# A change to a kernel

A Trainium2 kernel in Tile. Each change is traced through the code before it is run; then its result is given, and at the end why.

## The inputs

From the reference program:

~~~python
D_MODEL = 1024
BATCH = 1
SEQ = 256
DEPTH = 2
CHUNK = 64
Q_BLOCK = 128
HEAD_DIM = 64
N_HEADS_FOX = 6
N_HEADS_SB = 5
N_HEADS_DSA = 5
W_FOX = N_HEADS_FOX * HEAD_DIM
W_SB = N_HEADS_SB * HEAD_DIM
W_DSA = N_HEADS_DSA * HEAD_DIM
KV_LATENT = 128
N_IDX_HEADS = 4
IDX_DIM = 64
TOPK_MAX = 256
ROPE_THETA = 500000.0
ROPE_DIM = HEAD_DIM // 4
D_FF = 2816
N_BRANCH = 3
EPS = 1e-6
D_IN = 3 * W_FOX + N_HEADS_FOX + 3 * W_SB + W_DSA + KV_LATENT + N_IDX_HEADS * IDX_DIM + IDX_DIM + N_IDX_HEADS + N_BRANCH * D_MODEL
SWA_Q_HEADS = 8
SWA_KV_HEADS = 2
SWA_WINDOW = 128
MOBA_HEADS = 8
MOBA_BLOCK = 256
MOBA_TOPK = 3
MOBA_Q_CHUNK = 32
D_FF_2 = 4 * D_MODEL
ROPE_THETA_2 = 10000.0
NORM_EPS = 1e-6
NEG_INF = -1e30
SWA_Q_W = SWA_Q_HEADS * HEAD_DIM
SWA_KV_W = SWA_KV_HEADS * HEAD_DIM
MOBA_W = MOBA_HEADS * HEAD_DIM
IN_SPLITS = [SWA_Q_W, SWA_KV_W, SWA_KV_W, MOBA_W, MOBA_W, MOBA_W, D_MODEL, D_MODEL]
IN_W = int(sum(IN_SPLITS))
_drawn_inputs = setup_inputs
def setup_inputs(seed=0):
    out = dict(first_inputs(seed))
    for name, value in second_inputs(seed + 1).items():
        if name != "x":
            out[name + "_2"] = value
    return out
def setup_inputs(seed=0):
    import zlib
    import numpy as np
    out = dict(_drawn_inputs(seed))
    spreads = {}
    factors = {'g_kv_latent': 7.096,
     'g_idx_k': 3.031,
     'g_ffn2': 4.048,
     'g_final': 2.805,
     'rms_mix_2': 8.0,
     'q_norm_swa_2': 8.0,
     'k_norm_swa_2': 8.0,
     'q_norm_moba_2': 8.0,
     'k_norm_moba_2': 8.0,
     'swa_sinks_2': 8.0}
    for name, (base, spread) in spreads.items():
        noise = np.random.default_rng([zlib.crc32(name.encode()), seed]).standard_normal(out[name].shape)
        drawn = base * np.exp(spread * noise) if base else spread * noise
        out[name] = __import__('jax').numpy.asarray(drawn.astype(out[name].dtype))
    for name, factor in factors.items():
        out[name] = (out[name] * factor).astype(out[name].dtype)
    return out
~~~

## The kernel

This version passes the check below. Parts that the changes do not touch are left out, as marked.

~~~python
from contextlib import ExitStack
import concourse.bass as bass
import concourse.tile as tile
from concourse import mybir
from concourse._compat import with_exitstack
F32 = mybir.dt.float32
F32R = mybir.dt.float32r
BF16 = mybir.dt.bfloat16
I32 = mybir.dt.int32
AF = mybir.ActivationFunctionType
ALU = mybir.AluOpType
AX = mybir.AxisListType
PSUM = bass.MemoryType.PSUM
D = 1024
DFF = 2816
DFF2 = 4096
EPS = 1e-6
NEG = -1e30
BLOCKED = -3.0e38
TAKEN = -3.4e38
MAGIC = 12582912.0
NBUF = 7
LEAD = 3
SKEW = 4
JOB_GAP = 2
PREP_WAIT = 3
PI = 3.1415925
TWO_PI = (6.28125, 0.0019350051879882812, 3.0199159819567e-07)
COLS = {}
# ... lines 30 to 40 left out
NCOLS = _n
@with_exitstack
def tile_kernel(ctx: ExitStack, tc: tile.TileContext, a, out, stages=99):
    nc = tc.nc
    V, S, T, G = nc.vector, nc.scalar, nc.tensor, nc.gpsimd
    def pool(name, bufs, **kw):
        return ctx.enter_context(tc.tile_pool(name=name, bufs=bufs, **kw))
    const = pool("const", 1)
    rawp = pool("rawp", 3)
    hip = pool("hip", NBUF)
    lop = pool("lop", NBUF)
    adap = pool("adap", 2)
    s4p = pool("s4p", 17)
    s2p = pool("s2p", 16)
    small = pool("small", 6)
    mmp = pool("mmp", 3, space=PSUM)
    trp = pool("trp", 5, space=PSUM)
    ctx.enter_context(tc.manual_schedule())
    def slab4(shape, dt=F32):
        return s4p.tile(shape, dt, name="s4", tag="s4")
    def slab2(shape, dt=F32):
        return s2p.tile(shape, dt, name="s2", tag="s2")
    def bank():
        return trp.tile([128, 512], F32, name="tr")
    def row(name, l, n):
        ap = a[name]
        return bass.AP(tensor=ap.tensor, offset=ap.offset + l * ap.shape[-1], ap=[[0, 128], [1, n]])
    def bc(ap, shape):
        return ap.to_broadcast(shape)
    def tk(t):
        return slice(t * 128, (t + 1) * 128)
    x = [const.tile([128, D], F32, name=f"x{t}") for t in range(2)]
    ident = const.tile([128, 128], F32, name="ident")
    cols = const.tile([128, NCOLS], F32, name="cols")
    tri = const.tile([128, 512], F32, name="tri")
    ones = const.tile([128, 128], F32, name="ones")
    nhalf = const.tile([128, 8], F32, name="nhalf")
    identb = const.tile([128, 128], BF16, name="identb")
    masks = const.tile([128, 3, 128], BF16, name="masks")
    rope1 = const.tile([128, 2, 2, 16], F32, name="rope1")
    sin2 = const.tile([128, 2, 2, 32], F32, name="sin2")
    modc = [const.tile([128, 48], F32, name=f"modc{l}") for l in range(2)]
    csil = const.tile([128, 8], F32, name="csil")
    rowb = const.tile([128, 2, 96], F32, name="rowb")
    CAUSAL, STRICT_T, PREV = 0, 1, 2
    def gcol(name, l):
        c = COLS[name, l]
        return cols[:, c:c + 8]
    def setup_late():
        mk = slab2([128, 3, 128])
        nc.sync.dma_start(out=tri, in_=a["tri"])
        nc.sync.dma_start(out=mk, in_=a["masks"])
        nc.sync.dma_start(out=rope1, in_=a["rope1"])
        pi = small.tile([128, 2], I32, name="pi")
        pf = small.tile([128, 2], F32, name="pf")
        inv = small.tile([128, 32], F32, name="inv")
        nc.sync.dma_start(out=pi, in_=a["pos"])
        nc.sync.dma_start(out=inv, in_=bass.AP(tensor=a["inv"].tensor, offset=a["inv"].offset, ap=[[0, 128], [1, 32]]))
        for l in range(2):
            nc.sync.dma_start(out=rowb[:, l, 0:6], in_=row("b_forget", l, 6))
            nc.sync.dma_start(out=rowb[:, l, 8:16], in_=row("swa_sinks_2", l, 8))
            nc.sync.dma_start(out=rowb[:, l, 32:96], in_=row("g_idx_k", l, 64))
        yield 4
        V.tensor_copy(masks, mk)
        V.tensor_copy(identb, ident)
        for l in range(2):
            V.tensor_scalar(rowb[:, l, 16:24], rowb[:, l, 8:16], -1.0, None, op0=ALU.mult)
        S.activation(csil, cols[:, COLS["c_2"]:COLS["c_2"] + 8], AF.Silu)
        V.tensor_copy(pf, pi)
        w = slab2([128, 3, 2, 32])
        ang, n, nh = w[:, 0], w[:, 1], w[:, 2]
        for t in range(2):
            V.tensor_scalar(ang[:, t], inv, pf[:, t:t + 1], None, op0=ALU.mult)
        for first in (True, False):
            V.tensor_scalar(n, ang, 0.15915494309189535, MAGIC, op0=ALU.mult, op1=ALU.add)
            V.tensor_scalar(n, n, -MAGIC, None, op0=ALU.add)
# ... lines 117 to 125 left out
        V.tensor_scalar(nh, ang, 1.5707963267948966, None, op0=ALU.add)
        V.tensor_scalar(n, nh, PI, -6.283185307179586, op0=ALU.is_gt, op1=ALU.mult)
        V.tensor_add(nh, nh, n)
        V.tensor_scalar(nh, nh, PI, -PI, op0=ALU.min, op1=ALU.max)
        V.tensor_scalar(ang, ang, PI, -PI, op0=ALU.min, op1=ALU.max)
        S.activation(sin2[:, :, 0], nh, AF.Sin)
        S.activation(sin2[:, :, 1], ang, AF.Sin)
        spawn(launcher())
        spawn(chores())
    chains = []
    jobs = []
    def spawn(gen):
        chains.append([0, gen])
    def step():
        for c in list(chains):
            if c[0] > 1:
                c[0] -= 1
                continue
            try:
                c[0] = next(c[1]) or 1
            except StopIteration:
                chains.remove(c)
    def launcher():
        while True:
            if jobs and jobs[0][0]():
                spawn(jobs.pop(0)[1]())
                yield JOB_GAP
            else:
                yield 1
    def split(hi, lo, src):
        S.activation(hi, src, AF.Copy)
        V.tensor_sub(lo, src, hi.bitcast(F32))
    def transposes(src, n=128):
        pt = trp.tile([128, 4, 128], F32, name="tr")
        for i, s in enumerate(src):
            T.transpose(pt[:n, i, :], s, ident)
        return pt
    def chunks(src, k):
        return [src[:, i * 128:(i + 1) * 128] for i in range(k)]
    class HT:
        def __init__(self):
            self.q, self.done = {}, set()
        def tile(self, i):
            if i not in self.q:
                self.q[i] = (slab4([128, 4, 256], F32R), slab4([128, 4, 256], F32R))
            return self.q[i]
        def put(self, i, t, src, n=4, p=128):
            h, l = self.tile(i)
            split(h[:p, :n, tk(t)], l[:p, :n, tk(t)], src)
            self.mark(i, t)
        def mark(self, i, t):
            self.done.add((i, t))
        def ready(self, kc, t):
            return (kc // 4, t) in self.done
        def get(self, kc, t, p):
            h, l = self.q[kc // 4]
            return h[:p, kc % 4, tk(t)], l[:p, kc % 4, tk(t)]
    class Block:
        def __init__(self, ap, K, n0, n, h, after, skew=False):
            self.ap, self.K, self.n0, self.n, self.h, self.after, self.skew = ap, K, n0, n, h, after, skew
            self.ps = {}
            self.rows = [min(128, K - k) for k in range(0, K, 128)]
    plan = []
    class Prep:
        def __init__(self, kind, A=None, sh=None, gB=None, filler=None):
            self.kind, self.A, self.sh, self.gB, self.filler = kind, A, sh, gB, filler
            self.hT = HT()
            w = const.tile([128, 2, 8], F32, name=f"prep{len(preps)}")
            preps.append(self)
            self.ms = w
            self.r = [w[:, t, 4:5] for t in range(2)]
        def half(self, t, nh):
# ... lines 198 to 200 left out
            S.activation(junk, xs, AF.Square, scale=1.0 / 32, accum_out=ms[:, nh:nh + 1])
            if self.kind == "final":
                gB = self.gB[nh]
                V.tensor_tensor(xs, xs, gB, op=ALU.mult)
                S.activation(junk, xs, AF.Square, scale=1.0 / 32, accum_out=ms[:, 2 + nh:3 + nh])
            if nh == 1:
                V.tensor_scalar(ms[:, 0:1], ms[:, 0:1], ms[:, 1:2], EPS, op0=ALU.add, op1=ALU.add)
                G.tensor_tensor(self.r[t], ms[:, 0:1], nhalf[:, 0:1], op=ALU.pow)
            if self.kind == 1:
                yield 2
                self.put(t, nh, xs)
                return
            if nh == 0:
                return
            rr = self.r[t]
            if self.kind == "final":
                rr = ms[:, 5:6]
                V.tensor_scalar(ms[:, 2:3], ms[:, 2:3], ms[:, 3:4], None, op0=ALU.add)
                V.tensor_scalar(ms[:, 2:3], ms[:, 2:3], self.r[t], self.r[t], op0=ALU.mult, op1=ALU.mult)
# ... lines 220 to 225 left out
            yield PREP_WAIT
            if self.filler and t == 0:
                self.filler()
            for i in range(2):
                self.put(t, i, xr[i])
            if self.kind == "final":
                for i in range(2):
                    xs = x[t][:, i * 512:(i + 1) * 512]
                    V.tensor_scalar(xs, xs, self.r[t], None, op0=ALU.mult)
        def put(self, t, nh, src):
            pt = transposes(chunks(src, 4))
            tmp = slab2([128, 4, 128])
            A = self.A[:, nh * 4:nh * 4 + 4]
            if self.kind == 1:
                V.tensor_tensor(tmp, pt, bc(A[:, :, None], [128, 4, 128]), op=ALU.mult)
            else:
                sh = self.sh[:, nh * 4:nh * 4 + 4]
                for i in range(4):
                    V.tensor_scalar(tmp[:, i], pt[:, i], A[:, i:i + 1], sh[:, i:i + 1], op0=ALU.mult, op1=ALU.add)
            self.hT.put(nh, t, tmp)
    preps = []
    def chores():
        for l in range(2):
            w = a["w_ada_2"][l].rearrange("(p k) n -> p k n", k=8)
            for s in range(12):
                acc = slab2([128, 512])
                for kq in range(4):
                    raw = adap.tile([128, 2, 512], F32, name="adaw")
                    nc.sync.dma_start(out=raw, in_=w[:, kq * 2:kq * 2 + 2, s * 512:(s + 1) * 512])
                    yield 6
                    for k in range(2):
                        c = csil[:, kq * 2 + k:kq * 2 + k + 1]
                        if kq == 0 and k == 0:
                            V.tensor_scalar(acc, raw[:, 0], c, None, op0=ALU.mult)
                        else:
                            V.scalar_tensor_tensor(acc, raw[:, k], c, acc, op0=ALU.mult, op1=ALU.add)
                yield 2
                ps = bank()
                for i in range(4):
                    T.matmul(ps[:, i:i + 1], acc[:, i * 128:(i + 1) * 128], ones[:, 0:1], start=True, stop=True)
                m = modc[l][:, s * 4:s * 4 + 4]
                b = COLS["b_ada_2", l] + s * 4
                V.tensor_tensor(m, ps[:, 0:4], cols[:, b:b + 4], op=ALU.add)
                v, h = divmod(s, 2)
                if v in (1, 4):
                    g = COLS["rms_mix_2" if v == 1 else "rms_mlp_2", l] + h * 4
                    V.scalar_tensor_tensor(m, m, 1.0, cols[:, g:g + 4], op0=ALU.add, op1=ALU.mult)
                mod_done.add((l, s))
                yield 1
    mod_done = set()
    def gate_row(dst, l, v):
        for h in range(2):
            ps = bank()
            for i in range(4):
                c = v * 8 + h * 4 + i
                T.matmul(ps[:, i * 128:(i + 1) * 128], bc(modc[l][:, c:c + 1], [128, 128]), ident, start=True, stop=True)
            g = slab2([128, 512])
            S.activation(g, ps, AF.Copy)
            dst.append(g)
    def plan_ffn(l, prep, w_gu, w_down, nxt, skew=False):
        aT = HT()
        for j in range(6):
            n = min(512, DFF - j * 512)
            sg = {}
            def silu(t, ps, n=n, sg=sg):
                sg[t] = slab2([128, 512])
                S.activation(sg[t][:, :n], ps[:, :n], AF.Silu, scale=prep.r[t])
                yield
            def mul(t, ps, n=n, sg=sg, j=j):
                act = slab2([128, 512])
                V.scalar_tensor_tensor(act[:, :n], ps[:, :n], prep.r[t], sg.pop(t)[:, :n], op0=ALU.mult, op1=ALU.mult)
                yield 3
                pt = transposes(chunks(act, n // 128))
                aT.put(j, t, pt[:, :n // 128], n // 128)
            plan.append(Block(w_gu[l], D, j * 512, n, prep.hT, silu, skew=skew and j == 0))
            plan.append(Block(w_gu[l], D, DFF + j * 512, n, prep.hT, mul))
        for nh in range(2):
            def add(t, ps, nh=nh):
                xs = x[t][:, nh * 512:(nh + 1) * 512]
                V.scalar_tensor_tensor(xs, ps, 0.5, xs, op0=ALU.mult, op1=ALU.add)
                yield from nxt.half(t, nh)
            plan.append(Block(w_down[l], DFF, nh * 512, 512, aT, add))
    TS = ((0, 128), (128, 256))
    def softmax_head(qT, kT, masked, scale, deliver, sink=None):
# ... lines 310 to 315 left out
        st = small.tile([128, 8], F32, name="st")
# ... lines 317 to 326 left out
        P = slab2([128, 384])
# ... lines 328 to 340 left out
        PT = slab2([128, 384])
# ... lines 342 to 344 left out
    class Pairs(HT):
        def __init__(self, heads):
            super().__init__()
            self.n, self.ps, self.got = heads, {}, 0
        def ready(self, kc, t):
            return self.got == self.n
        def put_head(self, h, PT, v0, v1):
            if h // 2 not in self.ps:
                self.ps[h // 2] = bank()
            ps = self.ps[h // 2]
            o = (h % 2) * 64
            T.matmul(ps[o:o + 64, 0:256], v0, PT[:, 0:256], start=True, stop=False)
            T.matmul(ps[o:o + 64, 128:256], v1, PT[:, 256:384], start=False, stop=True)
            if h % 2 or h == self.n - 1:
                p = o + 64
                hi, lo = self.tile(0)
                split(hi[:p, h // 2], lo[:p, h // 2], ps[:p, 0:256])
            self.got += 1
    def plan_mixer(l, prep, nxt):
        w = a["w_in"][l]
        hT, r = prep.hT, prep.r
        F = {}
        flags = set()
        def rope(v, t, heads):
            s = slab2([128, 2, 6, 16])
            z = v[:, :, 0:16]
            for cs in range(2):
                V.tensor_tensor(s[:, cs, :heads], z, bc(rope1[:, t, cs, None, :], [128, heads, 16]), op=ALU.mult)
            V.tensor_sub(v[:, :, 0:8], s[:, 0, :heads, 0:8], s[:, 1, :heads, 8:16])
            V.tensor_add(v[:, :, 8:16], s[:, 0, :heads, 8:16], s[:, 1, :heads, 0:8])
        def idx(t, ps):
            if t == 0:
                F["iT"] = slab4([128, 4, 256])
                F["wi"] = const.tile([128, 2, 8], F32, name=f"wi{l}")
                F["wkv"] = const.tile([128, 128], F32, name=f"wkv{l}")
# ... lines 380 to 382 left out
            I = slab2([128, 512])
# ... lines 384 to 399 left out
            S.activation(iT[:, 0:3, tk(t)], pt[:, 1:4], AF.Copy)
            flags.add(("idx", t))
            if t == 1:
                spawn(index_scores())
        def index_scores():
            yield 1
            iT = F["iT"]
            acc = slab2([128, 384])
            for h in range(4):
                o = (h % 2) * 64
                sp = bank()
                for t, (c0, wd) in enumerate(TS):
                    T.matmul(sp[:, c0:c0 + wd], iT[o:o + 64, h // 2, tk(t)], iT[o:o + 64, 2, 0:wd], start=True, stop=True)
                if h:
                    rl = slab2([128, 384])
                    S.activation(rl, sp[:, 0:384], AF.Relu)
                for t, (c0, wd) in enumerate(TS):
                    A, c = acc[:, c0:c0 + wd], F["wi"][:, t, h:h + 1]
                    if h == 0:
                        V.tensor_scalar(A, sp[:, c0:c0 + wd], 0.0, c, op0=ALU.max, op1=ALU.mult)
                    else:
                        V.scalar_tensor_tensor(A, rl[:, c0:c0 + wd], c, A, op0=ALU.mult, op1=ALU.add)
                yield 1
            for t, (c0, wd) in enumerate(TS):
                V.memset(acc[0:64, c0 + wd - 64:c0 + wd], BLOCKED)
            for _ in range(8):
                for t, (c0, wd) in enumerate(TS):
                    m8 = small.tile([128, 8], F32, name="m8")
                    V.max(out=m8, in_=acc[:, c0:c0 + wd])
                    V.match_replace(out=acc[:, c0:c0 + wd], in_to_replace=m8, in_values=acc[:, c0:c0 + wd], imm_value=TAKEN)
                yield 1
            F["sel"] = slab2([128, 384], BF16)
            V.tensor_scalar(F["sel"], acc, -3.2e38, NEG, op0=ALU.is_gt, op1=ALU.mult)
            flags.add("sel")
        plan.append(Block(w, D, 2438, 452, hT, idx))
        yc = Pairs(5)
        def qc(t, ps):
            Q = slab2([128, 512])
            S.activation(Q[:, 0:320], ps[:, 0:320], AF.Copy, scale=r[t])
            while ("idx", t) not in flags:
                yield 1
            if t == 0:
                F["qcT"] = slab4([128, 4, 256])
                F["vc"] = slab2([128, 2, 64])
            kv = bank()
            T.matmul(kv[:, 0:128], F["iT"][:, 3, tk(t)], F["wkv"], start=True, stop=True)
            rk = F["wi"][:, t, 6:7]
            S.activation(Q[:, 320:384], kv[:, 0:64], AF.Copy, scale=rk)
            S.activation(F["vc"][:, t], kv[:, 64:128], AF.Copy, scale=rk)
            yield 1
            rope(Q[:, 0:384].rearrange("p (h d) -> p h d", d=64), t, 6)
            V.tensor_copy(Q[:, 384:448], Q[:, 320:384])
            V.tensor_copy(Q[:, 448:512], Q[:, 320:384])
            yield 3
            pt = transposes(chunks(Q, 4))
            S.activation(F["qcT"][:, :, tk(t)], pt, AF.Copy)
            flags.add(("qc", t))
        plan.append(Block(w, D, 2118, 320, hT, qc))
        def dsa_head(h):
            o = (h % 2) * 64
            sel, vc, qcT = F["sel"], F["vc"], F["qcT"]
            return softmax_head(qcT[o:o + 64, h // 2], qcT[o:o + 64, 3],
                                [(0, 0, 128, sel[:, 0:128]), (1, 0, 256, sel[:, 128:384])], 0.125,
                                lambda PT: yc.put_head(h, PT, vc[:, 0], vc[:, 1]))
        yb = Pairs(5)
        r8 = [prep.ms[:, t, 6:7] for t in range(2)]
        def sb_side(name, scale):
            def f(t, ps):
                if t == 0:
                    F[name] = slab4([128, 4, 256])
                z = slab2([128, 320])
                if name == "qb":
                    V.tensor_scalar(r8[t], r[t], 0.125, None, op0=ALU.mult)
                S.activation(z, ps[:, :320], AF.Copy, scale=scale[t])
                yield 3
                pt = transposes(chunks(z, 2))
                T.transpose(pt[:64, 2], z[:, 256:320], ident)
                V.tensor_copy(F[name][:, 0:2, tk(t)], pt[:, 0:2])
                V.tensor_copy(F[name][:64, 2, tk(t)], pt[:64, 2])
                flags.add((name, t))
            return f
        def value(name, n):
            def f(t, ps):
                F[name, t] = slab2([128, 512])
                S.activation(F[name, t][:, :n], ps[:, :n], AF.Copy, scale=r[t])
                flags.add((name, t))
                yield
            return f
        def sb_head(h):
            o = (h % 2) * 64
            q_, k_ = F["qb"][o:o + 64, h // 2], F["kb"][o:o + 64, h // 2]
            z = bank()
            T.matmul(z[:, 0:256], k_[:, 0:128], q_[:, 0:256], start=True, stop=False)
            T.matmul(z[:, 0:128], identb, masks[:, STRICT_T], start=False, stop=False)
            T.matmul(z[:, 256:384], k_[:, 128:256], q_[:, 128:256], start=False, stop=False)
            T.matmul(z[:, 256:384], identb, masks[:, STRICT_T], start=False, stop=True)
            e = slab2([128, 384])
            S.activation(e, z[:, 0:384], AF.Abs)
            S.activation(e, e, AF.Exp, scale=-1.0)
            S.activation(e, e, AF.Ln, bias=1.0)
            yield 2
            V.scalar_tensor_tensor(e, z[:, 0:384], 0.0, e, op0=ALU.max, op1=ALU.add)
            yield 2
            T.matmul(z[:, 0:384], tri[:, 256:384], e, start=False, stop=False, skip_group_check=True)
            T.matmul(z[:, 128:256], tri[:, 384:512], e[:, 256:384], start=False, stop=True, skip_group_check=True)
            at = slab2([128, 384])
            S.activation(at, z[:, 0:384], AF.Exp)
            yield 2
            yb.put_head(h, at, F["vb", 0][:, h * 64:(h + 1) * 64], F["vb", 1][:, h * 64:(h + 1) * 64])
        plan.append(Block(w, D, 1158, 320, hT, sb_side("qb", r8)))
        plan.append(Block(w, D, 1478, 320, hT, sb_side("kb", r)))
        plan.append(Block(w, D, 1798, 320, hT, value("vb", 320)))
        ya = Pairs(6)
        vf = value("va", 390)
        def va(t, ps):
            yield from vf(t, ps)
            if t == 0:
                return
            f = small.tile([128, 2, 6], F32, name="f")
            fa = small.tile([128, 2, 6], F32, name="fa")
            for u in range(2):
                V.tensor_add(f[:, u], F["va", u][:, 384:390], rowb[:, l, 0:6])
            S.activation(fa, f, AF.Abs)
            S.activation(fa, fa, AF.Exp, scale=-1.0)
            S.activation(fa, fa, AF.Ln, bias=1.0)
            V.tensor_scalar(f, f, 0.0, None, op0=ALU.min)
            V.tensor_sub(f, fa, f)
            V.tensor_scalar(f, f, 8.0, None, op0=ALU.mult)
            yield 4
            ps = bank()
            T.matmul(ps[:, 0:6], tri[:, 0:128], f[:, 0], start=True, stop=True)
            T.matmul(ps[:, 8:14], ones, f[:, 0], start=True, stop=False)
            T.matmul(ps[:, 8:14], tri[:, 0:128], f[:, 1], start=False, stop=True)
            F["c8"] = small.tile([128, 2, 8], F32, name="c8")
            V.tensor_copy(F["c8"][:, :, 0:6], ps[:, 0:16].rearrange("p (a b) -> p a b", a=2)[:, :, 0:6])
            flags.add("c8")
        def qa(t, ps):
            if t == 0:
                F["qe"], F["qo"] = slab4([128, 4, 256]), slab4([128, 4, 256])
# ... lines 539 to 547 left out
            V.tensor_copy(F["qo"][64:128, 0:3, tk(t)], pt[64:128, 0:3])
            flags.add(("qa", t))
        def ka(t, ps):
            if t == 0:
                F["ke"], F["ko"] = slab4([128, 4, 256]), slab4([128, 4, 256])
# ... lines 553 to 557 left out
            S.activation(zo[:, :, 64:128], kv[:, :, 1], AF.Copy, scale=r[t])
            while "c8" not in flags:
                yield 1
            c = F["c8"][:, t, 0:6].rearrange("p (h e) -> p h e", e=2)
            V.tensor_copy(ze[:, :, 64:65], c[:, :, 0:1])
            V.tensor_copy(zo[:, :, 0:1], c[:, :, 1:2])
            yield 2
            for z, nm in ((ze, "ke"), (zo, "ko")):
                pt = transposes([z[:, i] for i in range(3)])
                S.activation(F[nm][:, 0:3, tk(t)], pt[:, 0:3], AF.Copy)
            flags.add(("ka", t))
        plan.append(Block(w, D, 768, 390, hT, va))
        plan.append(Block(w, D, 0, 384, hT, qa))
        plan.append(Block(w, D, 384, 384, hT, ka))
        def fox_head(h):
            e = "eo"[h % 2]
            return softmax_head(F["q" + e][:, h // 2], F["k" + e][:, h // 2],
                                [(0, 0, 128, masks[:, CAUSAL]), (1, 128, 128, masks[:, CAUSAL])], 0.125,
                                lambda PT: ya.put_head(h, PT, F["va", 0][:, h * 64:(h + 1) * 64], F["va", 1][:, h * 64:(h + 1) * 64]))
        def have(*names):
            return lambda: all((n, t) in flags for n in names for t in range(2))
        plan.append(lambda: (
            [jobs.append((lambda: "sel" in flags and have("qc")(), lambda h=h: dsa_head(h))) for h in range(5)],
            [jobs.append((have("qb", "kb", "vb"), lambda h=h: sb_head(h))) for h in range(5)],
            [jobs.append((have("qa", "ka", "va"), lambda h=h: fox_head(h))) for h in range(6)]))
        gates, mT = {}, HT()
        def gate(i, nh):
            def f(t, ps):
                gates[i, nh, t] = slab2([128, 512])
                S.activation(gates[i, nh, t], ps, AF.Copy, scale=r[t])
                yield
            plan.append(Block(w, D, 2890 + i * D + nh * 512, 512, hT, f))
        for nh in range(2):
            for i in range(3):
                gate(i, nh)
            plan_merge(nh, ((yc, a["w_up_dsa"][l], 320, 2), (yb, a["w_up_sb"][l], 320, 1), (ya, a["w_up_fox"][l], 384, 0)), gates, mT)
        for nh in range(2):
            def add(t, ps, nh=nh):
                xs = x[t][:, nh * 512:(nh + 1) * 512]
                V.tensor_add(xs, ps, xs)
                yield from nxt.half(t, nh)
            plan.append(Block(a["w_out"][l], D, nh * 512, 512, mT, add))
    def plan_merge(nh, branches, gates, mT):
        mg = {}
        for j, (y, wu, K, i) in enumerate(branches):
            def f(t, ps, i=i, j=j):
                g = gates.pop((i, nh, t))
                S.activation(g, g, AF.Sigmoid)
                V.tensor_tensor(g, ps, g, op=ALU.mult)
                if j:
                    V.tensor_add(mg[t], mg[t], g)
                else:
                    mg[t] = g
                if j == len(branches) - 1:
                    yield 2
                    mT.put(nh, t, transposes(chunks(mg.pop(t), 4)))
                yield
            plan.append(Block(wu, K, nh * 512, 512, y, f))
    def plan_mix2(l, prep, nxt):
        w = a["w_in_2"][l]
        hT = prep.hT
        F = {}
        flags = set()
        NM = ("q_norm_swa_2", "k_norm_swa_2", "q_norm_moba_2", "k_norm_moba_2")
        def tables():
            F["tabs"] = slab4([128, 4, 2, 2, 2, 32])
            gs = slab2([128, 4, 64])
            for i, nm in enumerate(NM):
                nc.sync.dma_start(out=gs[:, i], in_=row(nm, l, 64))
            for i in range(4):
                for t in range(2):
                    for cs in range(2):
                        V.tensor_tensor(F["tabs"][:, i, t, cs], gs[:, i].rearrange("p (a b) -> p a b", a=2),
                                        bc(sin2[:, t, cs, None, :], [128, 2, 32]), op=ALU.mult)
                yield 1
        plan.append(lambda: spawn(tables()))
        def moments(src, heads, dst):
            n = heads * 64
            sq = slab2([128, 512])
            S.activation(sq[:, :n], src, AF.Square, scale=0.125)
            V.tensor_reduce(dst, sq[:, :n].rearrange("p (h d) -> p h d", d=64), axis=AX.X, op=ALU.add)
            V.tensor_scalar(dst, dst, EPS, None, op0=ALU.add)
            G.tensor_tensor(dst, dst, nhalf[:, :heads], op=ALU.pow)
        def rotated(src, heads, t, i, dst):
            s1, s2 = slab2([128, 8, 2, 32]), slab2([128, 8, 2, 32])
            for cs, o in ((0, s1), (1, s2)):
                tab = F["tabs"][:, i, t, cs].rearrange("p a b -> p (a b)")
                V.tensor_tensor(o[:, :heads].rearrange("p h a b -> p h (a b)"), src,
                                bc(tab[:, None, :], [128, heads, 64]), op=ALU.mult)
            V.tensor_sub(dst[:, :, 0], s1[:, :heads, 0], s2[:, :heads, 1])
            V.tensor_add(dst[:, :, 1], s1[:, :heads, 1], s2[:, :heads, 0])
        def q_side(name, i):
            def f(t, ps):
                if t == 0:
                    F[name] = slab4([128, 4, 256])
                    F[name, "r"] = const.tile([128, 2, 2, 8], F32, name=f"{name}r{l}")
                rr = F[name, "r"][:, t]
                moments(ps, 8, rr[:, 0])
                V.tensor_scalar(rr[:, 1], rr[:, 0], -0.125, None, op0=ALU.mult)
                V.tensor_scalar(rr[:, 0], rr[:, 0], 0.125, None, op0=ALU.mult)
                y = slab2([128, 8, 2, 32])
                rotated(ps.rearrange("p (h d) -> p h d", d=64), 8, t, i, y)
                yield 4
                pt = transposes(chunks(y.rearrange("p h a b -> p (h a b)"), 4))
                S.activation(F[name][:, :, tk(t)], pt, AF.Copy)
                flags.add((name, t))
            return f
        def normed(src, heads, t, i, y):
            rr = small.tile([128, 8], F32, name="rr")
            moments(src, heads, rr[:, :heads])
            yield 1
            xn = slab2([128, 8, 64])
            V.tensor_tensor(xn[:, :heads], src.rearrange("p (h d) -> p h d", d=64), bc(rr[:, :heads, None], [128, heads, 64]), op=ALU.mult)
            rotated(xn[:, :heads], heads, t, i, y)
        def ka(t, ps):
            if t == 0:
                F["ka"] = slab4([128, 4, 256])
                F["va"] = slab2([128, 2, 128])
            S.activation(F["va"][:, t], ps[:, 128:256], AF.Copy)
            y = slab2([128, 8, 2, 32])
            yield from normed(ps[:, 0:128], 2, t, 1, y[:, 0:2])
# ... lines 679 to 681 left out
            pt = transposes(chunks(y[:, 4:8].rearrange("p h a b -> p (h a b)"), 2))
            S.activation(F["ka"][:, 0:2, tk(t)], pt[:, 0:2], AF.Copy)
            flags.add(("ka", t))
        def kb(t, ps):
            if t == 0:
                F["kb"] = slab4([128, 4, 256])
            y = slab2([128, 8, 2, 32])
            yield from normed(ps, 8, t, 3, y)
            yield 4
            pt = transposes(chunks(y.rearrange("p h a b -> p (h a b)"), 4))
            S.activation(F["kb"][:, :, tk(t)], pt, AF.Copy)
            flags.add(("kb", t))
        def vb(t, ps):
            F["vb", t] = slab2([128, 512])
            S.activation(F["vb", t], ps, AF.Copy)
            flags.add(("vb", t))
            yield
        ya, yb = Pairs(8), Pairs(8)
        def scales(name, h):
            return lambda t: (F[name, "r"][:, t, 0, h:h + 1], F[name, "r"][:, t, 1, h:h + 1])
        def swa_head(h):
            o, g = (h % 2) * 64, (h // 4) * 64
            return softmax_head(F["qa"][o:o + 64, h // 2], F["ka"][o:o + 64, h // 4],
                                [(0, 0, 128, masks[:, CAUSAL]), (1, 0, 128, masks[:, PREV]), (1, 128, 128, masks[:, CAUSAL])],
                                scales("qa", h), lambda PT: ya.put_head(h, PT, F["va"][:, 0, g:g + 64], F["va"][:, 1, g:g + 64]),
                                sink=(rowb[:, l, 8 + h:9 + h], rowb[:, l, 16 + h:17 + h]))
        def moba_head(h):
            o = (h % 2) * 64
            return softmax_head(F["qb"][o:o + 64, h // 2], F["kb"][o:o + 64, h // 2],
                                [(0, 0, 128, masks[:, CAUSAL]), (1, 128, 128, masks[:, CAUSAL])], scales("qb", h),
                                lambda PT: yb.put_head(h, PT, F["vb", 0][:, h * 64:(h + 1) * 64], F["vb", 1][:, h * 64:(h + 1) * 64]))
        def have(*names):
            return lambda: all((n, t) in flags for n in names for t in range(2))
        plan.append(Block(w, D, 0, 512, hT, q_side("qa", 0), skew=True))
        plan.append(Block(w, D, 512, 256, hT, ka))
        plan.append(Block(w, D, 768, 512, hT, q_side("qb", 2)))
        plan.append(Block(w, D, 1280, 512, hT, kb))
        plan.append(Block(w, D, 1792, 512, hT, vb))
        plan.append(lambda: (
            [jobs.append((have("qa", "ka"), lambda h=h: swa_head(h))) for h in range(8)],
            [jobs.append((have("qb", "kb", "vb"), lambda h=h: moba_head(h))) for h in range(8)]))
        gates, mT, gt = {}, HT(), []
        def gate(i, nh):
            def f(t, ps):
                gates[i, nh, t] = slab2([128, 512])
                S.activation(gates[i, nh, t], ps, AF.Copy)
                yield
            plan.append(Block(w, D, 2304 + i * D + nh * 512, 512, hT, f))
        for i, nh in ((0, 0), (1, 0), (0, 1)):
            gate(i, nh)
        for nh in range(2):
            if nh:
                gate(1, 1)
            plan_merge(nh, ((ya, a["w_o_swa_2"][l], 512, 0), (yb, a["w_o_moba_2"][l], 512, 1)), gates, mT)
        plan.append(lambda: gate_row(gt, l, 2))
        plan_res(a["w_out_2"][l], D, mT, gt, nxt)
    def plan_res(w, K, hT, gt, nxt):
        for nh in range(2):
            def add(t, ps, nh=nh):
                xs = x[t][:, nh * 512:(nh + 1) * 512]
                tmp = slab2([128, 512])
                V.tensor_tensor(tmp, ps, gt[nh], op=ALU.mult)
                V.tensor_add(xs, xs, tmp)
                if nxt is not None:
                    yield from nxt(t, nh)
                yield
            plan.append(Block(w, K, nh * 512, 512, hT, add))
    def plan_mlp2(l, prep, gt, nxt):
        for part in range(2):
            uT = HT()
            for j in range(4):
                def up(t, ps, j=j, uT=uT):
                    u = slab2([128, 512])
                    S.activation(u, ps, AF.Relu)
                    V.tensor_tensor(u, ps, u, op=ALU.mult)
                    yield 3
                    uT.put(j, t, transposes(chunks(u, 4)))
                plan.append(Block(a["w_up_2"][l], D, part * 2048 + j * 512, 512, prep.hT, up, skew=(part == 0 and j == 0)))
            plan_res(a["w_down_2"][l][part * 2048:(part + 1) * 2048], 2048, uT, gt, nxt if part else None)
    p_ffn = [Prep(1, gcol("g_ffn1", 0))]
    seq = 0
    p = p_ffn[0]
    for l in range(2):
# ... lines 765 to 770 left out
        gB = []
        q = Prep(1, gcol("g_ffn1", 1)) if l == 0 else Prep("final", modc[0][:, 8:16], modc[0][:, 0:8], gB=gB)
        if l == 1:
            def load_gB():
                for h in range(2):
                    g = slab2([128, 512])
                    ap = a["g_final"]
                    nc.sync.dma_start(out=g, in_=bass.AP(tensor=ap.tensor, offset=ap.offset + h * 512, ap=[[0, 128], [1, 512]]))
                    gB.append(g)
            plan.append(load_gB)
# ... lines 781 to 783 left out
    def store(t, nh):
        nc.sync.dma_start(out=out[0, tk(t), nh * 512:(nh + 1) * 512], in_=x[t][:, nh * 512:(nh + 1) * 512])
        yield
# ... lines 787 to 789 left out
        plan_mix2(l, p, q.half and (lambda t, nh, q=q: q.half(t, nh)))
        plan.append("stage")
        p = Prep(2, modc[1][:, 8:16], modc[1][:, 0:8]) if l == 0 else None
        plan_mlp2(l, q, gt, store if p is None else (lambda t, nh, p=p: p.half(t, nh)))
# ... lines 794 to 804 left out
    pieces, groups = [], []
# ... lines 806 to 825 left out
    def emit_dma(gi):
        b, gr = groups[gi]
        raw = rawp.tile([128, 4, 512], F32, name="raw")
        full = [k for k in gr if b.rows[k] == 128]
        k0 = gr.start
        if full:
            nc.sync.dma_start(out=raw[:, :len(full), :b.n],
                              in_=b.ap[k0 * 128:(k0 + len(full)) * 128, b.n0:b.n0 + b.n].rearrange("(k p) n -> p k n", p=128))
        for k in gr:
            if b.rows[k] != 128:
                nc.sync.dma_start(out=raw[:b.rows[k], k - k0, :b.n], in_=b.ap[k * 128:k * 128 + b.rows[k], b.n0:b.n0 + b.n])
        raws[gi] = raw
    def emit_split(pi, lo_part):
        bi, gi, ks = pieces[pi]
        b = blocks[bi]
        if not lo_part:
            parts[pi] = (hip.tile([128, 2, 512], F32R, name="whi"), lop.tile([128, 2, 512], F32R, name="wlo"))
        hi, lo = parts[pi]
        o = ks.start - groups[gi][1].start
        m = len(ks)
        if b.rows[ks[-1]] == 128:
            todo = [(128, slice(0, m), slice(o, o + m))]
        else:
            todo = [(b.rows[k], i, o + i) for i, k in enumerate(ks)]
        for pr, d, e in todo:
            h, src = hi[:pr, d, :b.n], raws[gi][:pr, e, :b.n]
            if lo_part:
                V.tensor_sub(lo[:pr, d, :b.n], src, h.bitcast(F32))
            else:
                S.activation(h, src, AF.Copy)
    def splits_to(p):
        nonlocal nh_, nl
        while nl <= p:
            while nh_ <= min(nl + 1, len(pieces) - 1):
                emit_split(nh_, False)
                nh_ += 1
            emit_split(nl, True)
            nl += 1
    nh_ = nl = 0
    nd = 0
    def run_ahead(p):
        nonlocal nd
        last = min(p + LEAD, len(pieces) - 1)
        while nd < len(groups) and nd <= pieces[last][1] + 2:
            emit_dma(nd)
            nd += 1
        return last
    for h in range(2):
        for t in range(2):
            nc.sync.dma_start(out=x[t][:, h * 512:(h + 1) * 512], in_=a["x"][0, tk(t), h * 512:(h + 1) * 512])
        if h == 0:
            nc.sync.dma_start(out=ident, in_=a["ident"])
            nc.sync.dma_start(out=cols, in_=a["cols"])
    V.memset(ones, 1.0)
    V.memset(nhalf, -0.5)
    run_ahead(0)
    p0 = p_ffn[0]
    for h in range(2):
        gens = [p0.half(t, h) for t in range(2)]
        for g in gens:
            next(g)
        for g in gens:
            for _ in g:
                pass
        if h == 0:
            splits_to(0)
    spawn(setup_late())
    for ui, (pi, t) in enumerate(units):
        bi, gi, ks = pieces[pi]
        b = blocks[bi]
        for hk in hooks.pop(bi, []):
            hk()
        last = run_ahead(pi)
        for wait in range(400):
            step()
            if all(b.h.ready(k, t) for k in ks):
                break
        else:
            raise RuntimeError(f"block {bi} never ready")
        splits_to(pi)
        if t not in b.ps:
            b.ps[t] = mmp.tile([128, 512], F32, name="mm")
# ... lines 908 to 925 left out
_NATURAL = ["x", "w_ffn1_gu", "w_ffn1_down", "w_in", "b_forget", "w_kv_up", "g_idx_k", "w_up_fox", "w_up_sb", "w_up_dsa",
# ... lines 927 to 957 left out
def kernel(**inputs):
# ... lines 959 to 962 left out
    for name, v in host_arrays(inputs).items():
        arrays[f"in_{name}_dram"] = v
        aps[name] = nc.dram_tensor(f"in_{name}_dram", v.shape, mybir.dt.from_np(v.dtype), kind="ExternalInput").ap()
    out = nc.dram_tensor("out_0_dram", (1, 256, D), F32, kind="ExternalOutput").ap()
# ... lines 967 to 971 left out
~~~

## The check

Each version is built for the chip and then run in the instruction-level simulator with its race detector on. The run must end, and the outputs must be finite and agree with the reference within bounds. A version can fail by a data race, a semaphore race, a deadlock, NaN or inf, wrong values, a read of memory that it has not written, or a refusal by the build. The simulator fills memory that was never written with NaN and refuses most reads of bytes that still belong to an earlier tile. Tile gives a tile its slot at its first write; tiles of one tag take their slots in the order in which the code first writes them, while other ready work may be reordered; a deadlock over slots is found when the kernel is built. The race detector takes semaphore waits and drains, with what follows from them, as order. Queue order serves between TensorE's matmuls and transposes, except in the row-tile case below; on another engine it does not order a compute instruction's write after an earlier compute instruction's read, whatever the distance. It also counts as data races, when nothing orders them, two engines on one PSUM bank and 32-partition quadrant, reads included; two matmuls from different row tiles of one tiling mode into one bank and quadrant; and two Pool instructions in which different Q7 cores both read or both write the same 16 partitions, the cores being counted from each operand's start partition. A wait on an engine's compute instruction covers its earlier compute instructions. Most reads of SBUF or PSUM bytes last written under another tensor's name are refused, padding included.

## Change 1, to the kernel above

~~~diff
--- before.py
+++ after.py
@@ -49,9 +49,8 @@
     rawp = pool("rawp", 3)
     hip = pool("hip", NBUF)
     lop = pool("lop", NBUF)
-    adap = pool("adap", 2)
     s4p = pool("s4p", 17)
-    s2p = pool("s2p", 16)
+    s2p = pool("s2p", 20)
     small = pool("small", 6)
     mmp = pool("mmp", 3, space=PSUM)
     trp = pool("trp", 5, space=PSUM)
@@ -100,7 +99,7 @@
             nc.sync.dma_start(out=rowb[:, l, 0:6], in_=row("b_forget", l, 6))
             nc.sync.dma_start(out=rowb[:, l, 8:16], in_=row("swa_sinks_2", l, 8))
             nc.sync.dma_start(out=rowb[:, l, 32:96], in_=row("g_idx_k", l, 64))
-        yield 4
+        yield 14
         V.tensor_copy(masks, mk)
         V.tensor_copy(identb, ident)
         for l in range(2):
@@ -147,11 +146,13 @@
                 chains.remove(c)
     def launcher():
         while True:
-            if jobs and jobs[0][0]():
-                spawn(jobs.pop(0)[1]())
-                yield JOB_GAP
-            else:
-                yield 1
+            kind = next((k for k in jobs if k[0]()), None)
+            while kind is not None and kind[2]:
+                spawn(kind[2].pop(0)())
+                yield kind[1]
+            if kind is not None:
+                jobs.remove(kind)
+            yield 1
     def split(hi, lo, src):
         S.activation(hi, src, AF.Copy)
         V.tensor_sub(lo, src, hi.bitcast(F32))
@@ -207,7 +208,7 @@
                 V.tensor_scalar(ms[:, 0:1], ms[:, 0:1], ms[:, 1:2], EPS, op0=ALU.add, op1=ALU.add)
                 G.tensor_tensor(self.r[t], ms[:, 0:1], nhalf[:, 0:1], op=ALU.pow)
             if self.kind == 1:
-                yield 2
+                yield 2 if nh else 6
                 self.put(t, nh, xs)
                 return
             if nh == 0:
@@ -249,17 +250,20 @@
             w = a["w_ada_2"][l].rearrange("(p k) n -> p k n", k=8)
             for s in range(12):
                 acc = slab2([128, 512])
-                for kq in range(4):
-                    raw = adap.tile([128, 2, 512], F32, name="adaw")
-                    nc.sync.dma_start(out=raw, in_=w[:, kq * 2:kq * 2 + 2, s * 512:(s + 1) * 512])
-                    yield 6
-                    for k in range(2):
-                        c = csil[:, kq * 2 + k:kq * 2 + k + 1]
-                        if kq == 0 and k == 0:
-                            V.tensor_scalar(acc, raw[:, 0], c, None, op0=ALU.mult)
+                nxt = None
+                for k in range(9):
+                    raw = nxt
+                    if k < 8:
+                        nxt = slab2([128, 512])
+                        nc.sync.dma_start(out=nxt, in_=w[:, k, s * 512:(s + 1) * 512])
+                    yield 3
+                    if raw is not None:
+                        c = csil[:, k - 1:k]
+                        if k == 1:
+                            V.tensor_scalar(acc, raw, c, None, op0=ALU.mult)
                         else:
-                            V.scalar_tensor_tensor(acc, raw[:, k], c, acc, op0=ALU.mult, op1=ALU.add)
-                yield 2
+                            V.scalar_tensor_tensor(acc, raw, c, acc, op0=ALU.mult, op1=ALU.add)
+                yield 4
                 ps = bank()
                 for i in range(4):
                     T.matmul(ps[:, i:i + 1], acc[:, i * 128:(i + 1) * 128], ones[:, 0:1], start=True, stop=True)
@@ -427,11 +431,10 @@
                     m8 = small.tile([128, 8], F32, name="m8")
                     V.max(out=m8, in_=acc[:, c0:c0 + wd])
                     V.match_replace(out=acc[:, c0:c0 + wd], in_to_replace=m8, in_values=acc[:, c0:c0 + wd], imm_value=TAKEN)
-                yield 1
+                    yield 1
             F["sel"] = slab2([128, 384], BF16)
             V.tensor_scalar(F["sel"], acc, -3.2e38, NEG, op0=ALU.is_gt, op1=ALU.mult)
             flags.add("sel")
-        plan.append(Block(w, D, 2438, 452, hT, idx))
         yc = Pairs(5)
         def qc(t, ps):
             Q = slab2([128, 512])
@@ -454,7 +457,6 @@
             pt = transposes(chunks(Q, 4))
             S.activation(F["qcT"][:, :, tk(t)], pt, AF.Copy)
             flags.add(("qc", t))
-        plan.append(Block(w, D, 2118, 320, hT, qc))
         def dsa_head(h):
             o = (h % 2) * 64
             sel, vc, qcT = F["sel"], F["vc"], F["qcT"]
@@ -506,9 +508,6 @@
             S.activation(at, z[:, 0:384], AF.Exp)
             yield 2
             yb.put_head(h, at, F["vb", 0][:, h * 64:(h + 1) * 64], F["vb", 1][:, h * 64:(h + 1) * 64])
-        plan.append(Block(w, D, 1158, 320, hT, sb_side("qb", r8)))
-        plan.append(Block(w, D, 1478, 320, hT, sb_side("kb", r)))
-        plan.append(Block(w, D, 1798, 320, hT, value("vb", 320)))
         ya = Pairs(6)
         vf = value("va", 390)
         def va(t, ps):
@@ -566,7 +565,12 @@
                 pt = transposes([z[:, i] for i in range(3)])
                 S.activation(F[nm][:, 0:3, tk(t)], pt[:, 0:3], AF.Copy)
             flags.add(("ka", t))
+        plan.append(Block(w, D, 2438, 452, hT, idx))
+        plan.append(Block(w, D, 1798, 320, hT, value("vb", 320)))
+        plan.append(Block(w, D, 2118, 320, hT, qc))
         plan.append(Block(w, D, 768, 390, hT, va))
+        plan.append(Block(w, D, 1158, 320, hT, sb_side("qb", r8)))
+        plan.append(Block(w, D, 1478, 320, hT, sb_side("kb", r)))
         plan.append(Block(w, D, 0, 384, hT, qa))
         plan.append(Block(w, D, 384, 384, hT, ka))
         def fox_head(h):
@@ -577,9 +581,9 @@
         def have(*names):
             return lambda: all((n, t) in flags for n in names for t in range(2))
         plan.append(lambda: (
-            [jobs.append((lambda: "sel" in flags and have("qc")(), lambda h=h: dsa_head(h))) for h in range(5)],
-            [jobs.append((have("qb", "kb", "vb"), lambda h=h: sb_head(h))) for h in range(5)],
-            [jobs.append((have("qa", "ka", "va"), lambda h=h: fox_head(h))) for h in range(6)]))
+            jobs.append((have("qb", "kb", "vb"), 3, [lambda h=h: sb_head(h) for h in range(5)])),
+            jobs.append((have("qa", "ka", "va"), JOB_GAP, [lambda h=h: fox_head(h) for h in range(6)])),
+            jobs.append((lambda: "sel" in flags and have("qc")(), JOB_GAP, [lambda h=h: dsa_head(h) for h in range(5)]))))
         gates, mT = {}, HT()
         def gate(i, nh):
             def f(t, ps):
@@ -589,7 +593,10 @@
             plan.append(Block(w, D, 2890 + i * D + nh * 512, 512, hT, f))
         for nh in range(2):
             for i in range(3):
-                gate(i, nh)
+                if (i, nh) != (0, 1):
+                    gate(i, nh)
+            if nh == 0:
+                gate(0, 1)
             plan_merge(nh, ((yc, a["w_up_dsa"][l], 320, 2), (yb, a["w_up_sb"][l], 320, 1), (ya, a["w_up_fox"][l], 384, 0)), gates, mT)
         for nh in range(2):
             def add(t, ps, nh=nh):
@@ -712,14 +719,9 @@
                                 lambda PT: yb.put_head(h, PT, F["vb", 0][:, h * 64:(h + 1) * 64], F["vb", 1][:, h * 64:(h + 1) * 64]))
         def have(*names):
             return lambda: all((n, t) in flags for n in names for t in range(2))
-        plan.append(Block(w, D, 0, 512, hT, q_side("qa", 0), skew=True))
-        plan.append(Block(w, D, 512, 256, hT, ka))
-        plan.append(Block(w, D, 768, 512, hT, q_side("qb", 2)))
-        plan.append(Block(w, D, 1280, 512, hT, kb))
-        plan.append(Block(w, D, 1792, 512, hT, vb))
-        plan.append(lambda: (
-            [jobs.append((have("qa", "ka"), lambda h=h: swa_head(h))) for h in range(8)],
-            [jobs.append((have("qb", "kb", "vb"), lambda h=h: moba_head(h))) for h in range(8)]))
+        jobs2 = lambda: (
+            jobs.append((have("qa", "ka"), JOB_GAP, [lambda h=h: swa_head(h) for h in range(8)])),
+            jobs.append((have("qb", "kb", "vb"), JOB_GAP, [lambda h=h: moba_head(h) for h in range(8)])))
         gates, mT, gt = {}, HT(), []
         def gate(i, nh):
             def f(t, ps):
@@ -727,11 +729,16 @@
                 S.activation(gates[i, nh, t], ps, AF.Copy)
                 yield
             plan.append(Block(w, D, 2304 + i * D + nh * 512, 512, hT, f))
-        for i, nh in ((0, 0), (1, 0), (0, 1)):
+        plan.append(Block(w, D, 0, 512, hT, q_side("qa", 0), skew=True))
+        plan.append(jobs2)
+        plan.append(Block(w, D, 1792, 512, hT, vb))
+        plan.append(Block(w, D, 512, 256, hT, ka))
+        plan.append(Block(w, D, 768, 512, hT, q_side("qb", 2)))
+        gate(0, 0)
+        plan.append(Block(w, D, 1280, 512, hT, kb))
+        for i, nh in ((1, 0), (0, 1), (1, 1)):
             gate(i, nh)
         for nh in range(2):
-            if nh:
-                gate(1, 1)
             plan_merge(nh, ((ya, a["w_o_swa_2"][l], 512, 0), (yb, a["w_o_moba_2"][l], 512, 1)), gates, mT)
         plan.append(lambda: gate_row(gt, l, 2))
         plan_res(a["w_out_2"][l], D, mT, gt, nxt)
@@ -866,7 +873,7 @@
     def run_ahead(p):
         nonlocal nd
         last = min(p + LEAD, len(pieces) - 1)
-        while nd < len(groups) and nd <= pieces[last][1] + 2:
+        while nd < len(groups) and nd <= pieces[min(nl, len(pieces) - 1)][1] + 2:
             emit_dma(nd)
             nd += 1
         return last
~~~

### Trace

1. Hunks in order.
 - Pools: `adap` removed, `s2p` 16 to 20 slots.
 - `setup_late`: `yield 14`.
 - `launcher`: a job entry is now (ready, gap, list of heads).
 - `half`: kind 1 waits 6 steps when `nh == 0`.
 - `chores`: eight [128,512] loads per `s`, in tag `s2`, through a rotating `nxt`.
 - `index_scores`: a yield after every `match_replace`.
 - `plan_mixer`: block order idx, vb, qc, va, qb, kb, qa, ka. Heads go sb, fox, dsa. Gate (0,1) moves before the first merge.
 - `plan_mix2`: jobs are queued after the qa block; vb moves forward; kb follows gate (0,0); gate (1,1) comes before the merges.
 - `run_ahead`: its bound comes from `nl` instead of `last`.

2. Space. `adaw` took 2 x 2 x 512 x 4 = 8192 bytes per partition. The four new `s2` slots take 4 x 2048 = 8192 bytes. The total is unchanged.

3. `chores`. At k=0, `raw` is None and `nxt` gets column block 0. At k=1, `raw` is block 0 and `nxt` becomes block 1; after the yield, `c = csil[:, 0:1]` starts `acc`. At k=4, `raw` is block 3 with `csil[:, 3:4]`. At k=8 no load is made, and `raw` is block 7 with `csil[:, 7:8]`. All eight products are added once, and `acc` is first written by the k==1 branch. Each raw tile is fully written by its own DMA under its own name. `w[:, k, ...]` is a [128,512] source with contiguous rows, so it is legal on the sync queue.

4. Does `modc` arrive in time? One `s` costs 9 x 3 + 4 + 1 = 32 steps, so 24 of them cost 768 (before: 27 x 24 = 648). `modc[0]` is complete near step 400. The first half has, per layer, about two ffn parts of 12 x 8 + 2 x 22 = 140 units, and a mixer of 64 + 48 + 24 + 16 = 152, if the left-out plan lines hold two ffn calls. That is about 864 units, each with at least one `step()`. `modc[0]` is first needed by the final Prep at the end of that stretch, and `modc[1]` later still. This closes.

5. `setup_late` delayed: `csil` is written before `spawn(chores())`, in the same generator. `masks`, `rowb` and `rope1` serve the mixer, over 100 units later, so 14 steps are harmless. The lines left out there are unaffected.

6. `launcher`. With the first sb entry ready, it spawns head 0, yields 3, and so on until `kind[2]` is empty; then `jobs.remove(kind)` drops that tuple. Could a later entry starve? Each ready list is finite, and `next` scans all entries, so an unready first entry no longer blocks. Every late-bound name carries `h=h`. This closes.

7. `half` with 6 steps. The chain reads x half 0 after the wait. Does anything rewrite that half meanwhile? Its next writer is the next residual block, which needs matmuls whose `ready` demands this very `put` through `self.mark`. The initial loop drains the generators outright. Closed.

8. `index_scores` yields inside the t loop: `acc` is touched by this chain alone, and `m8` is written and read before the yield. `sel` appears after both ranges have all eight passes, before the flag.

9. Mixer order. `qc` still waits on `("idx", t)`, and idx precedes it. `r8` is written in the qb function before its own use. `ka` waits on `c8`, which `va` makes two or more blocks earlier. The gates map holds (0,0),(1,0),(2,0),(0,1), then nh=1 adds (1,1),(2,1); every `gates.pop((i, nh, t))` finds its key.

10. `s2` slots while the mixer heads run, at the end of four gate blocks (32 units): gates 8, chores 3, vc 1, sel 1, making 13. va 2 may remain, giving 15. vb is gone, since sb heads are spawned at 0, 3, ..., 12 and each ends about 6 steps later. Halfway, gates are 4 with va 2, vb 2, vc, sel and chores 3: 13, leaving seven for e/at or P/PT. The head body of `softmax_head` is left out, so its exact overlap is not counted, but the gap of 2 is unchanged.

11. `s4` slots, 17. Mixer: hT 4, qcT, qb, kb, qe, qo, ke, ko 7, yb 2, ya 2 at the sb/fox overlap: 15, or 16 if `iT` lingered. By the dsa heads, qb and kb are free. At the merges: hT 4, Pairs 6, mT 2 = 12, and mT's other 2 come only after hT has ended. Mix2 at worst: hT 4, tabs 1, q/k 4, Pairs 4 = 13 before mT; moving gate (1,1) forward ends hT before mT needs its 4. Closed.

12. PSUM `tr`, 5 banks. An sb head holds `z` for 4 steps from its first matmul to the last Exp. With gap 3 at most two are live, plus one Pairs bank and one transient transpose, so 4; gap 2 would have given more. Pair banks close on odd heads or on the last one. The early swa heads in mix2 meet transient transpose banks of qb/kb, which are written and read within one chain step.

13. Mix2 jobs. `jobs2` fires before the vb block, but the heads wait on `have("qa","ka")`, and moba on qb, kb and vb. `F["va"]` and `F["ka"]` are written before the ka flags. `ya` and `yb` are defined before `jobs2`. Peak `s2` late: va 1, vb 2, gates 8 = 11 of 20, nine left; formerly 9 of 16, seven left. During kb: va, vb and gate (0,0) make 5, and y, sq, xn, s1, s2 with another y make 6, leaving nine as well.

14. `run_ahead`. Can a split need a group not loaded? At the start nl=0 loads groups 0 to 2. `splits_to(0)` leaves nl=1, nh_=2. If the left-out loop tail splits to `last`=3, nh_ reaches piece 4, which with two pieces per group is group 2: loaded. Afterwards nl rises by about one per new piece, and the high split goes one past it, at most one or two groups on. Slots: groups g, g+1, g+2 with g that of piece nl; all pieces below nl are already split, so group g-1 has ended. Three live tiles fit `rawp` 3. A raw load therefore waits only on earlier code, which also keeps the chores' loads behind it on the sync queue from being caught in a cycle.

15. Weighing. No fault was found in data flow, legality or space. The riskiest new access is the chores' DMA into the shared `s2` tag from the in-order sync queue. It is closed by the 20 slots and by the `nl` bound, which leaves every slot wait pointing backwards. The remaining doubt is the uncounted overlap in `softmax_head`, which could give a slot deadlock. The forecast is a pass.

Verdict before the run: it passes the check (chance of passing: 77 in 100).

### Result

The version passed the check.

## Why change 1 passed

A near version deadlocked:

~~~text
DeadlockException: Deadlock detected!
Tile raw_1576 (needed by I-1577, InstDMACopy from kernel.py::839) is waiting for a slot of tag 'raw' (without tag= or offset=, a tile's tag is its name) of pool 'rawp' (bufs=3); all of that tag's slots are held by raw_1440, raw_1484, raw_1528.
If the tiles on a line above must be live at the same time, raise bufs= for their tag or give some of them another tag.
  line 974, in kernel: with tile.TileContext(nc) as tc:
~~~

From that version to this one:

~~~diff
--- before.py
+++ after.py
@@ -874,5 +874,5 @@
         nonlocal nd
         last = min(p + LEAD, len(pieces) - 1)
-        while nd < len(groups) and nd <= pieces[last][1] + 2:
+        while nd < len(groups) and nd <= pieces[min(nl, len(pieces) - 1)][1] + 2:
             emit_dma(nd)
             nd += 1
~~~

The easiest break was the raw-load lookahead. The near version differs only in its bound, `pieces[last][1] + 2`, where `last` is `p + LEAD`. `run_ahead(pi)` comes before the `step()` loop and `splits_to(pi)`, so pieces up to `last` may still be unsplit. If `nl` is behind `last` by a group, four or more `raw` tiles are live and `rawp` has 3 slots. The message shows exactly that: `raw_1576` waits while `raw_1440`, `raw_1484` and `raw_1528` hold every slot.

A late release alone need not deadlock. Likely the cycle runs through the sync queue: the load waits at its head, and a chore load emitted during `step()` waits behind it. The message names only the raw wait, not that chain.

The old bound also stands in the passing kernel, where chore loads had `adap`. Which difference protected it is not pinned by a run.

With `pieces[min(nl, len(pieces) - 1)][1] + 2`, only groups g, g+1, g+2 are requested, where g holds piece `nl`. Every earlier group has both splits emitted, so the slot needed depends on code already emitted. The rule deciding the case, that a tile waits for a free slot of its tag, comes from the message.

On a chip. No chip run of this version is shown, and a pass in the simulator leaves that open.

The trace in hindsight. The forecast was right, and step 14 decided it: three live groups fit three slots, and a raw load waits only on earlier code. The near run supports that reading. False: step 12, "gap 2 would have given more". An sb head emits its last read of `z` four steps after its start. With gap 2 the third head starts in that same step but later in the chain list, so two are live in code order, as with gap 3. Step 14's start assumed what the left-out loop tail splits, and step 4's 864 units assumed two ffn calls per layer. Steps 10 and 15 left the `softmax_head` overlap open; the result settles that it does not deadlock in this version.

To carry over. When loads sharing an in-order queue gain new consumers or shorter waits, count the live tiles at the prefetch bound from the first piece whose releasing split is not yet emitted, not from the piece intended next.
